# A change to a kernel

A Trainium2 kernel in raw Bass. Each change is traced through the code before it is run; then its result is given, and at the end why.

## The inputs

From the reference program:

~~~python
D_MODEL = 1024
BATCH = 1
SEQ = 512
DEPTH = 2
CHUNK = 64
MEM_LEN = 256
N_MIXERS = 2
N_A = (DEPTH + 1) // 2
N_B = DEPTH // 2
D_LRU = D_MODEL // 2
LRU_BLOCKS = 8
LRU_BLK = D_LRU // LRU_BLOCKS
CONV_WIDTH = 4
LRU_C = 8.0
FOX_HEADS = 8
FOX_HD = 64
FOX_WIDTH = FOX_HEADS * FOX_HD
Q_BLOCK = 128
XA_HEADS = 4
XA_HD = 128
XA_WIDTH = XA_HEADS * XA_HD
D_FF = 4 * D_MODEL
EPS = 1e-6
NEG_INF = -1e30
D_RWKV = D_MODEL // 2
HEAD_SIZE = 64
N_HEADS = D_RWKV // HEAD_SIZE
D_DECAY_LORA = max(32, int(round(1.8 * D_MODEL ** 0.5 / 32)) * 32)
D_AAA_LORA = max(32, int(round(1.8 * D_MODEL ** 0.5 / 32)) * 32)
D_MV_LORA = max(32, int(round(0.7 * D_MODEL ** 0.5 / 32)) * 32)
D_GATE_LORA = max(32, int(round(0.6 * D_MODEL ** 0.8 / 32)) * 32)
D_POOL = D_MODEL // 2
POOL_WINDOWS = (2, 4, 8, 16)
N_POOL_GROUPS = len(POOL_WINDOWS)
POOL_GROUP = D_POOL // N_POOL_GROUPS
D_FF_2 = ((8 * D_MODEL // 3 + 255) // 256) * 256
N_IN = N_SHIFT + D_POOL + 2 * D_MODEL
def setup_inputs(seed=0):
    out = dict(first_inputs(seed))
    for name, value in second_inputs(seed + 1).items():
        if name != "x":
            out[name + "_2"] = value
    return out
def setup_inputs(seed=0):
    import zlib
    import numpy as np
    out = dict(_drawn_inputs(seed))
    spreads = {}
    factors = {'norm_mem': 8.0,
     'xa_q_gain': 8.0,
     'xa_k_gain': 8.0,
     'b_rgate': 8.0,
     'b_igate': 8.0,
     'fox_q_gain': 8.0,
     'fox_k_gain': 8.0,
     'norm1_g_2': 3.423,
     'v_down_2': 5.148,
     'mu_v_2': 8.0,
     'w_up_2': 8.0,
     'a0_2': 8.0,
     'a_up_2': 3.713,
     'v0_2': 41.435,
     'v_up_2': 5.525,
     'k_k_2': 35.336,
     'k_a_2': 5.481,
     'r_k_2': 2.855,
     'lnx_g_2': 7.761,
     'lnx_b_2': 64.0,
     'pool_scale_2': 5.754,
     'norm2_g_2': 7.276}
    for name, (base, spread) in spreads.items():
        noise = np.random.default_rng([zlib.crc32(name.encode()), seed]).standard_normal(out[name].shape)
        drawn = base * np.exp(spread * noise) if base else spread * noise
        out[name] = __import__('jax').numpy.asarray(drawn.astype(out[name].dtype))
    for name, factor in factors.items():
        out[name] = (out[name] * factor).astype(out[name].dtype)
    return out
~~~

## The kernel

This version passes the check below. Parts that the changes do not touch are left out, as marked.

~~~python
from contextlib import ExitStack
import concourse.bass as bass
from concourse import mybir
F32 = mybir.dt.float32
F32R = mybir.dt.float32r
ALU = mybir.AluOpType
ACT = mybir.ActivationFunctionType
AX = mybir.AxisListType
P = 128
D = 1024
T = 512
KT = D // P
NT = T // P
# ... lines 14 to 18 left out
HD = 64
XA_H = 4
CH = 64
# ... lines 22 to 34 left out
WIDE = SLAB + FOX_H
# ... lines 36 to 55 left out
    tiles = [
        [("norm_mix", 16), ("norm_mem", 16), ("norm_mlp", 16), ("conv_w", 16), ("conv_b", 4), ("b_rgate", 4),
         ("b_igate", 4), ("lru_lambda", 4), ("xa_q_gain", 2), ("xa_k_gain", 2), ("fox_q_gain", 1),
         ("fox_k_gain", 1), ("c_2", 8), ("final_g_2", 8), ("norm1_g_2", 16)],
        [("norm2_g_2", 16), ("w0_2", 8), ("a0_2", 8), ("v0_2", 4), ("k_k_2", 8), ("k_a_2", 8), ("r_k_2", 8),
         ("lnx_g_2", 8), ("lnx_b_2", 8), ("pool_scale_2", 8), ("mu_shift_2", 30),
# ... lines 62 to 64 left out
    at = {}
    for i, tile in enumerate(tiles):
        row = 0
# ... lines 68 to 72 left out
class Plan:
# ... lines 74 to 78 left out
        self.bank, self.turn = [], []
        self.ring, self.at, self.uses, self.kept = list(range(BANKS)), 0, [0] * BANKS, {}
# ... lines 81 to 85 left out
        self.ring, self.at = self.ring[self.at:] + self.ring[:self.at] + [self.kept.pop(name)], 0
    def add(self, *key, kept=None):
        assert key not in self.job, key
        if kept:
            b = self.kept[kept]
        else:
            b = self.ring[self.at]
            self.at = (self.at + 1) % len(self.ring)
        self.bank.append(b)
        self.turn.append(self.uses[b])
        self.uses[b] += 1
        self.job[key] = self.n
        self.n += 1
    def pair(self, *key):
        for i in range(2):
            self.add(*key, i)
# ... lines 102 to 113 left out
        self.add(name, l, s, b, kept=kept)
# ... lines 115 to 135 left out
    def walk(self):
# ... lines 137 to 143 left out
        for l in range(2):
# ... lines 145 to 192 left out
            for c in range(CHUNKS1):
                for s in range(4):
                    self.slab_jobs("up", (l, c), s, 2)
                    if (c, s) == (0, 0):
                        self.add("ms", 2 * l + 1)
                self.lin("down", (l, c), 4)
        for l in range(2):
            for r in range(3) if l == 0 else ():
                self.add("mr", 1, r)
            self.add("ms", 4 + 2 * l)
# ... lines 203 to 223 left out
            self.pair("L", l, 0)
            self.pair("LT", l, 0)
            self.block("v2", l, 0, 1)
            for m in range(NT + 1):
                p = m - 1
# ... lines 229 to 235 stand in the diff
                    self.pair("Arb", l, p)
                    self.pair("S", l, p, 0)
                    self.block("z", l, p // 2, p % 2)
                    self.pair("U", l, p)
                    self.pair("Y", l, p)
                    break
                for n in range(len(LEVELS)):
                    self.pair("LM", l, m, n)
                    if whole(m, n):
                        self.add("TR", l, m, n)
                    else:
                        self.pair("TR", l, m, n)
                    if m and n == 0:
                        self.pair("WU", l, p)
                    if m and n == 1:
                        self.pair("NH", l, p)
                    if m and n == 2:
                        self.pair("Ark", l, p)
                        self.pair("Arb", l, p)
                    if m and n == 3:
                        self.pair("S", l, p, 1)
# ... lines 257 to 262 left out
                    self.pair("MLM", l, m, n)
                    if m == 0 and n == 0:
                        self.block("v2", l, 1, 0, kept="values")
                    if m == 0 and n == 3:
# ... lines 267 to 273 stand in the diff
                        self.pair("U", l, p)
                    if m and n == 3:
                        self.pair("Y", l, p)
                    if n == 4:
                        self.add("tok", l, m, 3)
                        self.pair("Akk", l, m)
                if m + 1 < NT:
                    self.pair("L", l, m + 1)
                    self.pair("LT", l, m + 1)
                self.pair("AkkV", l, m)
                self.add("TF", l, m)
                if m:
                    self.block("z", l, p // 2, p % 2, kept="pieces")
            for t in range(4):
                self.add("g", l, t)
            self.block("g0", (l, 0), 0, 0)
# ... lines 290 to 302 left out
            self.add("ms", 5 + 2 * l)
# ... lines 304 to 315 left out
        self.add("ms", 8)
# ... lines 317 to 324 left out
    def step(self, ins):
        self.mark(ins)
        self.settle()
    def settle(self):
        self.eng.wait_ge(self.sem, self.n)
def program(nc, d, out):
    plan = Plan()
    J = plan.job
    VEC = vector_rows()
    ctx = ExitStack()
    with ctx:
        def sb(name, shape, dt=F32, at=None):
            return (at or ctx).enter_context(nc.sbuf_tensor(name, shape, dt))
        def sem(name):
            return ctx.enter_context(nc.semaphore(name))
        psum = ctx.enter_context(nc.psum_tensor("psum", [P, BANKS, 512], F32))
# ... lines 341 to 358 left out
        upto = sb("upto", [P, P], F32R)
# ... lines 360 to 366 stand in the diff
        epst = sb("epst", [P, 2])
# ... lines 368 to 376 left out
        PC = sb("PC", [P, 4, T // CH])
# ... lines 378 to 386 left out
        g_first = sb("g_first", [P, KT])
# ... lines 388 to 394 stand in the diff
        e.close()
# ... lines 396 to 400 left out
        mo = sb("mo", [P, 2 * KT * T])
# ... lines 402 to 405 left out
        sb("between", [P, 9 * T], F32, e)
# ... lines 407 to 409 left out
        def carve(buf, off, *shape):
            n = 1
            for x in shape:
                n *= x
            assert off + n <= buf.shape[1], (off, shape)
            v = buf[:, off:off + n]
            names = "abcd"[:len(shape)]
            if len(shape) == 1:
                return v
            return v.rearrange(f"p ({' '.join(names)}) -> p {' '.join(names)}",
                               **{k: s for k, s in zip(names, shape)})
        B = 4 * T
        x_tok = carve(mo, 0, NT, D)
        mem_tok = carve(mo, NT * D, MT_, D)
        mem_sq = carve(mo, NT * D + MT_ * D, D)
        g_rows = carve(mo, NT * D + (MT_ + 1) * D, P)
        lvl2 = carve(rest, 4 * B + 16, 6, P)
        blockm = carve(rest, 4 * B + 16 + 6 * P, 7, P)
        zeros, causal, strict, tri = (carve(rest, 82 * P + i * P, P) for i in range(4))
# ... lines 429 to 440 left out
        ada_rows = [carve(mo, 2 * B, 3, T), carve(rest, B + 9 * T, 3, T)]
# ... lines 442 to 445 left out
        U = carve(rest, o, 4, T + 3)
# ... lines 447 to 464 left out
        x_sq = carve(mo, 0, 4, T)
        mem_part = [slice(4, 8), slice(0, 4)]
        memh, meml = ([x[:, part, :].rearrange("p a (b n) -> p (a b) n", b=2) for part in mem_part] for x in (mh, ml))
        kn, qn, x_sq1 = carve(mo, 0, 4, T), carve(mo, 2 * B, 4, T), carve(mo, 3 * B, 4, T)
        m_sq1, m_rs1 = carve(mo, B, 4, MEM), carve(mo, B + 4 * MEM, 4, MEM)
        R2, K2, A2, KK, BON = (carve(rest, (1 + i) * B, 4, T) for i in range(5))
        o = 6 * B
        GL = carve(rest, o, 2, T)
        ST = carve(rest, o + 2 * T, 3, 4, HD)
# ... lines 474 to 481 left out
        SG, C2, X1, X2 = (carve(mo, i * B, 4, T) for i in range(4))
        Q = 8 * P
        LT, MT, T1 = (carve(mo, i * T, 2, 4, CH) for i in (0, 1, 3))
# ... lines 485 to 491 stand in the diff
        KhT = carve(mo, 7 * Q + T, T)
        HS = carve(mo, 7 * Q + T, 2, 4, HD)
        def ring_scratch(l):
            r = raw[:, 1 - plan.slab["g0", (l, 0), 0] % 2, :, :].rearrange("p k n -> p (k n)")
            wu = carve(r, 0, 8, P)
            return wu, wu[:, :, 0:HD], carve(r, Q, 4, P), [VU, carve(r, Q + T, T)]
        mixed = [K2[:, t, :] for t in range(4)] + [A2[:, t, :] for t in range(4)]
        Z = [K2[:, :, t * P:(t + 1) * P] for t in range(4)]
        pool_sum = carve(mo, 7 * Q, 2, T)
        o_val = carve(ho, 0, KT, T)
        o_tok = carve(mo, 0, NT, D)
        made = {}
        def S(name):
            if name not in made:
                made[name] = ctx.enter_context(nc.semaphore(name))
            return made[name]
# ... lines 508 to 529 left out
        def bank(job):
            return psum[:, plan.bank[job], :]
        def ready(eng, job, more=0):
            eng.wait_ge(written, job + 1 + more)
        def evacuated(eng, job, more=0):
            eng.wait_ge(bank_read[plan.bank[job]], plan.turn[job] + 1 + more)
# ... lines 536 to 553 left out
        def bc(m, n=4):
            return m.rearrange("p (a b) -> p a b", a=1).to_broadcast([P, n, m.shape[1]])
# ... lines 556 to 577 left out
        def _(sp):
# ... lines 579 to 593 left out
            for dst, src in vector_loads[0][1::2]:
                sp.dma_start(dst, src).then_inc(s_vec[0], 16)
# ... lines 596 to 598 left out
            def slab(g, src, K=KT, n=SLAB, more=0):
                if g >= 2:
                    sp.wait_ge(raw_used, g - 1 + more)
                dst = raw_wide[:, :, :] if n == WIDE else raw[:, g % 2, 0:K, 0:n]
                sp.dma_start(dst, src).then_inc(landed[g % 2], 16)
# ... lines 604 to 606 left out
            for l in range(2):
                if l == 0:
# ... lines 609 to 612 left out
                    for dst, src in vector_loads[1]:
                        sp.dma_start(dst, src).then_inc(s_vec[1], 16)
# ... lines 615 to 682 left out
        def _(pool):
# ... lines 684 to 687 left out
            pool.affine_select(out=ident[:, :], in_=zeros, compare_op=ALU.not_equal, fill=1.0, base=0,
                               pattern=[[-1, P]], channel_multiplier=1).then_inc(s_const, 1)
            pool.wait_ge(s_const, 2)
            q.step(pool.memset(blockm[:, :, :], 1.0))
# ... lines 692 to 710 left out
            q.step(pool.memset(keep[:, 0:T:CH], 0.0))
            q.step(pool.affine_select(out=causal, in_=zeros, compare_op=ALU.is_ge, fill=-1e30, base=0,
                                      pattern=[[-1, P]], channel_multiplier=1))
            q.step(pool.memset(tri, 1.0))
            q.step(pool.affine_select(out=tri, in_=tri, compare_op=ALU.is_ge, fill=0.0, base=0,
                                      pattern=[[1, P]], channel_multiplier=-1))
            q.step(pool.memset(pick, 0.0))
            for i in range(4):
                q.step(pool.affine_select(out=pick, in_=pick, compare_op=ALU.not_equal, fill=-1.0, base=-32 * i,
                                          pattern=[[-1, FOX_H]], channel_multiplier=1))
            for i in range(7):
                b = 2 ** i
                m = blockm[:, i, :].rearrange("p (a b) -> p a b", b=b)
                q.step(pool.affine_select(out=m, in_=m, compare_op=ALU.is_ge, fill=0.0, base=0,
                                          pattern=[[-b, P // b], [0, b]], channel_multiplier=1))
                q.step(pool.affine_select(out=m, in_=m, compare_op=ALU.is_ge, fill=0.0, base=b - 1,
                                          pattern=[[b, P // b], [0, b]], channel_multiplier=-1))
# ... lines 728 to 736 stand in the diff
                q.step(pool.affine_select(out=lvl2[:, i, :], in_=lvl2[:, i, :], compare_op=ALU.is_gt, fill=0.0, base=0,
                                          pattern=[[-1, P]], channel_multiplier=1))
            pool.tensor_tensor(lvl[:, :, :], lvl2[:, :, 0:CH], lvl2[:, :, CH:P], ALU.add).then_inc(s_const, 1)
# ... lines 740 to 760 left out
            def windows(l):
                ready(pool, J["Y", l, NT - 1, 1])
# ... lines 763 to 775 left out
            for l in range(2):
# ... lines 777 to 794 left out
                pool.tensor_tensor(K2, K2, C2, ALU.mult).then_inc(S("rows_decayed"), 1)
                pool.wait_ge(S("keys_decayed"), 2 * l + 2)
                pool.wait_ge(S("rows_decayed"), 2 * l + 1)
                pool.memset(MB, 0.0).then_inc(S("mb_zero"), 1)
                pool.wait_ge(S("values"), l + 1)
                pool.tensor_tensor(R2, R2, X1, ALU.mult).then_inc(S("rows_decayed"), 1)
# ... lines 801 to 804 left out
        def _(act):
# ... lines 806 to 820 left out
            def free(ins, job):
                ins.then_inc(bank_read[plan.bank[job]], 1)
# ... lines 823 to 873 left out
            def attention(name, l, units, base, parts, cols, o, between=None, fill=None):
                for i in range(units + STORE):
                    u = i - STORE
                    if u >= 0:
                        j = J[name + "_o", l, u]
                        ready(act, j)
                        dst, src = o(u, bank(j))
                        act.activation(dst, src, ACT.Copy).then_inc(S("att_hi"), 1)
                    if i < units:
                        act.wait_ge(S("att_max"), base + i + 1)
# ... lines 884 to 904 left out
            for dst, src in vector_loads[0][0::2]:
                act.dma_start(dst, src).then_inc(s_vec[0], 16)
# ... lines 907 to 944 left out
            for l in range(2):
# ... lines 946 to 953 left out
                if l == 0:
# ... lines 955 to 1005 left out
                    act.activation(U[:, :, 0:T], RB, ACT.Tanh, scale=-1.0).then_inc(S("lru_tanh"), 1)
# ... lines 1007 to 1014 left out
                    act.activation(U[:, :, 0:T], U[:, :, 0:T], ACT.Sqrt, scale=0.25).then_inc(S("lru_root"), 1)
# ... lines 1016 to 1035 left out
                else:
# ... lines 1037 to 1049 left out
                    def turned(name, dst, gain, tiles=range(4)):
                        for t in tiles:
                            j = J[name, t]
                            ready(act, j)
                            act.activation(dst[:, t, :], bank(j), ACT.Copy, scale=gain).then_inc(S("turned_hi"), 1)
# ... lines 1055 to 1177 left out
            for l in range(2):
# ... lines 1179 to 1239 left out
                WU, NU, WT, VT = ring_scratch(l)
                def token_major(m, x, dst):
                    j = J["tok", l, m, x]
                    ready(act, j)
                    free(act.activation(dst, bank(j), ACT.Copy), j)
                def four(j):
                    return bank(j)[:, 0:4 * CH].rearrange("p (t n) -> p t n", t=4)
                def turned_left(m):
                    for i in range(2):
                        j = J["LT", l, m, i]
                        ready(act, j)
                        free(act.activation(LT[:, i, :, :], four(j), ACT.Copy), j)
                def level(m, n):
# ... lines 1253 to 1257 left out
                    for c in range(0 if whole(m, n) else 2):
                        j = J["TR", l, m, n, c]
                        ready(act, j)
                        free(act.activation(MT[:, c, :, :], four(j), ACT.Copy), j)
                def keys_and_values(m):
                    for c in range(2):
                        s = slice(CH * c, CH * c + CH)
                        j = J["AkkV", l, m, c]
                        ready(act, j)
                        free(act.activation(KA[s, 1, :], bank(j)[s, :], ACT.Copy), j)
                def inverse(m):
                    j = J["TF", l, m]
                    ready(act, j)
                    p = bank(j).rearrange("p (t n) -> p t n", t=4)
                    for i in range(2):
                        for c in range(2):
                            s = slice(CH * c, CH * c + CH)
                            ins = act.activation(MB[s, 4 * i:4 * i + 4, s], p[CH * i:CH * i + CH, :, s], ACT.Copy)
                    free(ins, j)
                def keys_values_solved(m):
                    for i in range(2):
                        j = J["WU", l, m, i]
                        ready(act, j)
                        p = bank(j).rearrange("p (j n) -> p j n", j=4)
# ... lines 1282 to 1290 stand in the diff
                        act.wait_ge(S("gs_made"), (2 * NT - 1) * l + 2 * m + c + 1)
                        p = bank(j).rearrange("p (x j n) -> p x j n", x=2, j=4)
                        free(act.activation(HS[:, c, :, :], p[:, 1, :, :], ACT.Copy), j)
                def z_out(t):
                    j = J["z", l, t // 2, t % 2]
# ... lines 1296 to 1307 stand in the diff
                for m in range(NT):
                    level(m, 0)
# ... lines 1310 to 1331 left out
                    token_major(m, 0, KA[:, 0, :])
                    token_major(m, 1, BT)
                    if m:
                        act.wait_ge(S("state"), (4 * NT - 2) * l + 4 * m)
                    token_major(m, 2, KhT)
                    token_major(m, 3, VT[m % 2])
                    if m + 1 < NT:
                        turned_left(m + 1)
                    keys_and_values(m)
                    inverse(m)
                    if m:
                        z_out(m - 1)
                keys_values_solved(NT - 1)
                keys_turned(NT - 1)
                state_inputs(NT - 1)
                z_out(NT - 1)
                y_out(NT - 1)
                for i in range(2):
                    evacuated(act, J["Y", l, NT - 1, i])
                for t in range(4):
                    act.activation(GQ[:, t, :], R2[:, t, :], ACT.Square).then_inc(S("gn_sq"), 1)
# ... lines 1353 to 1361 left out
                for t in range(4):
                    act.wait_ge(S("ya_gated"), 4 * l + t + 1)
                    act.activation(mh[:, t, :], R2[:, t, :], ACT.Copy).then_inc(S("ya_hi"), 1)
# ... lines 1365 to 1461 left out
        def _(dve):
            q = Seq(dve, S("dve_seq"))
            def free(ins, job):
                ins.then_inc(bank_read[plan.bank[job]], 1)
# ... lines 1466 to 1568 left out
            def attention(name, l, units, base, width, factor, o, between=None, fill=None):
                for i in range(units + STORE):
# ... lines 1571 to 1582 left out
                    if u >= 0:
                        j = J[name + "_o", l, u]
                        dve.wait_ge(S("att_hi"), base + u + 1)
# ... lines 1586 to 1939 left out
            for l in range(2):
# ... lines 1941 to 1967 left out
                for t in range(4):
                    dve.tensor_scalar(KK[:, t, :], K2[:, t, :], V("k_k_2", 4 * l + t), None, ALU.mult).then_inc(S("kk_raw"), 1)
# ... lines 1970 to 1975 left out
                before_tiles(0, "r2", 0, R2)
# ... lines 1977 to 1988 left out
                dve.tensor_tensor(A2, X2, KK, ALU.mult).then_inc(S("b_made"), 1)
                dve.wait_ge(S("b_made"), l + 1)
                dve.wait_ge(S("decays"), 3 * l + 3)
                dve.tensor_tensor(A2, A2, C2, ALU.mult).then_inc(S("keys_decayed"), 1)
                dve.tensor_tensor(KK, KK, SG, ALU.mult).then_inc(S("keys_decayed"), 1)
                for b in range(2):
                    before_part("r2", 1, b, V("mu_shift_2", m0 + 2 + b), R2[:, 2 + b, :])
                lo(plan.slab["v2", l, 1])
                v_dst = VD if l else V2
                q.mark(dve.tensor_copy(PC[:, :, :], X1[:, :, CH - 1:T:CH]))
                q.mark(dve.memset(ST[:, 0, :, :], 0.0))
                q.settle()
                before_part("v2", 0, 0, V("mu_shift_2", m0 + 8), v_dst[:, 0, :])
                WU, NU, WT, VT = ring_scratch(l)
                def keys_scaled():
                    dve.wait_ge(S("rate_scaled"), 4 * l + 4)
                    q.step(dve.tensor_tensor(K2, X2, K2, ALU.mult))
                def bonus_in(t):
                    dve.scalar_tensor_tensor(X2[:, t, :], R2[:, t, :], V("r_k_2", 4 * l + t), K2[:, t, :], ALU.mult, ALU.mult)\
# ... lines 2008 to 2012 left out
                def bonus():
                    for t in range(4):
# ... lines 2015 to 2028 stand in the diff
                        ready(dve, j)
# ... lines 2030 to 2036 stand in the diff
                    for i in range(2):
# ... lines 2038 to 2040 left out
                        new = ST[a, (cc + 1) % 3, :, :]
# ... lines 2042 to 2046 left out
                def inverse_start(m):
                    for i in range(2):
                        j = J["L", l, m, i]
                        ready(dve, j)
                        free(dve.tensor_tensor(T1[:, i, :, :], pc4(j), bc(lvl[:, 0, :]), ALU.mult), j)
                    for i in range(2):
                        evacuated(dve, J["L", l, m, i])
                        dve.tensor_tensor(MM[m % 2][:, :, i, :], bc(ident2[:, :]), T1[:, i, :, :], ALU.subtract)\
                           .then_inc(S("inv_start"), 1)
                def level_left(m, n):
                    for c in range(2):
                        j = J["LM", l, m, n, c]
                        ready(dve, j)
                        free(dve.tensor_tensor(T1[:, c, :, :], pc4(j), bc(lvl[:, 1 + n, :]), ALU.mult), j)
                def level_right(m, n):
                    for i in range(2):
                        j = J["MLM", l, m, n, i]
                        ready(dve, j)
                        free(dve.tensor_tensor(MM[m % 2][:, :, i, :], MM[m % 2][:, :, i, :], pc4(j), ALU.subtract), j)
                def state_factors(m):
                    for c in state_chunks(m):
# ... lines 2068 to 2070 left out
                        dve.tensor_tensor(GS[:, c, :, :], bc(ident2[:, :]), p[:, 0, :, :], ALU.subtract)\
                           .then_inc(S("gs_made"), 1)
                def values_new(m):
                    for i in range(2):
                        j = J["U", l, m, i]
                        ready(dve, j)
                        free(dve.tensor_tensor(NU[:, 4 * i:4 * i + 4, :], WU[:, 4 * i:4 * i + 4, HD:P],
# ... lines 2078 to 2159 left out
                for t in range(7):
# ... lines 2161 to 2165 left out
                    if 1 <= t < 5:
                        evacuated(dve, J["gr", l, t - 1])
                        dve.tensor_tensor(R2[:, t - 1, :], R2[:, t - 1, :], BON[:, t - 1, :], ALU.add).then_inc(S("ya_gated"), 1)
# ... lines 2169 to 2292 left out
        def _(pe):
            todo = [0]
            def start(*key, c=0, jobs=0):
                j = J[key]
                assert j == todo[0], (key, j, todo)
                todo[0] += 1
                if plan.turn[j]:
                    pe.wait_ge(bank_read[plan.bank[j]], plan.turn[j] + (jobs // BANKS) * c)
                return bank(j)
            def done(ins):
                ins.then_inc(written, 1)
# ... lines 2304 to 2307 left out
            def ahead(*key):
                j = J[key]
                if plan.turn[j]:
                    pe.wait_ge(bank_read[plan.bank[j]], plan.turn[j])
                return bank(j)
# ... lines 2313 to 2462 left out
            def attention(name, l, units, base, scores, turn, values, between=None, fill=None):
                for i in range(units + VALUES):
# ... lines 2465 to 2467 left out
                    if 0 <= u < units:
                        if u == 0:
                            idle_products(10 if l else 6, name + "_t", l, u)
                        pe.wait_ge(S("att_probs"), base + u + 1)
# ... lines 2472 to 2529 left out
            for l in range(2):
# ... lines 2531 to 2590 left out
                else:
# ... lines 2592 to 2641 left out
                    half = [slice(0, HD), slice(HD, P)]
# ... lines 2643 to 2731 left out
            for l in range(2):
# ... lines 2733 to 2764 left out
                half = [slice(0, HD), slice(HD, P)]
# ... lines 2766 to 2772 left out
                WU, NU, WT, VT = ring_scratch(l)
# ... lines 2774 to 2781 left out
                linear("r2", l, 1, h, only=1)
                linear("v2", l, 0, h, only=0)
# ... lines 2784 to 2798 stand in the diff
                    src = (KK, A2, K2, V2)[x]
                    if (m, x) == (0, 3):
                        pe.wait_ge(S("values"), l + 1)
                    p = start("tok", l, m, x)
                    for t in range(4):
                        part, left = p[:, t * P:(t + 1) * P], src[:, t, m * P:(m + 1) * P]
                        if x == 3:
                            ins = pe.matmul(part, left, cent[:, :], start=True, stop=True)
                        else:
                            ins = pe.transpose(part, left, ident[:, :])
                    done(ins)
                def keys_times_values(m):
# ... lines 2811 to 2814 left out
                    for t in range(4):
                        for i in range(2):
                            for c in range(2):
                                s = chunk[c]
                                ins = pe.matmul(p[c][s, head(i, t)], AK[s, i, t, :], VT[m % 2][s, head(i, t)], start=True, stop=True)
                                if (t, i) == (3, 1):
                                    done(ins)
                def squares_of(name, m, left, right):
                    p = [start(name, l, m, i) for i in range(2)]
                    for t in range(4):
                        for c in range(2):
                            for i in range(2):
                                a, s = half[i], slice(m * P + CH * c, m * P + CH * c + CH)
                                ins = pe.matmul(p[i][chunk[c], t * CH:(t + 1) * CH], left[a, t, s], right[a, t, s],
                                                start=True, stop=True)
                                if (t, c) == (3, 1):
                                    done(ins)
# ... lines 2832 to 2836 left out
                def turned(m, n):
                    p = [start("TR", l, m, n, c) for c in range(2)]
                    for t in range(4):
                        for i in range(2):
                            for c in range(2):
                                ins = pe.matmul(p[c][half[i], t * CH:(t + 1) * CH], MM[m % 2][chunk[c], t, i, :], ident2[chunk[c], :],
# ... lines 2843 to 2845 left out
                def level_left(m, n):
# ... lines 2847 to 2853 left out
                    for t in range(4):
                        for i in range(2):
                            for c in range(2):
                                ins = pe.matmul(p[c][half[i], t * CH:(t + 1) * CH], LT[chunk[c], i, t, :], MM[m % 2][chunk[c], t, i, :],
# ... lines 2858 to 2864 left out
                def level_right(m, n):
# ... lines 2866 to 2872 left out
                    for t in range(4):
                        for c in range(2):
                            for i in range(2):
                                ins = pe.matmul(p[i][chunk[c], t * CH:(t + 1) * CH], MT[half[i], c, t, :], T1[half[i], c, t, :],
# ... lines 2877 to 2879 left out
                def inverse_turned(m):
                    for i in range(2):
                        evacuated(pe, J["MLM", l, m, len(LEVELS) - 1, i])
                    p = start("TF", l, m)
                    for t in range(4):
                        ins = pe.transpose(p[:, t * P:(t + 1) * P], MM[m % 2][:, t, :, :].rearrange("p i n -> p (i n)"), ident[:, :])
                    done(ins)
                def solve(m):
                    evacuated(pe, J["TF", l, m])
# ... lines 2889 to 2891 left out
                    for i in range(2):
                        p = start("WU", l, m, i)
                        for t in range(4):
# ... lines 2895 to 2906 stand in the diff
                        for i in range(2):
                            evacuated(pe, J["WU", l, m, i])
# ... lines 2909 to 2911 left out
                    for t in ts:
                        g = slice(t * HD, (t + 1) * HD)
                        w = slice(4 * HD + t * HD, 4 * HD + (t + 1) * HD)
                        for i in range(2):
                            for c in cs:
                                s = chunk[c]
                                pe.matmul(p[c][half[i], g], WU[s, 4 * i + t, 0:HD], BT[s, head(i, t)], start=True, stop=True)
                        for i in range(2):
                            for c in cs:
                                s = chunk[c]
                                pe.matmul(p[c][half[i], w], KhT[s, head(i, t)], VT[m % 2][s, head(i, t)], start=True, stop=False)
                        for i in range(2):
                            for c in cs:
                                s = chunk[c]
                                ins = pe.matmul(p[c][half[i], w], BT[s, head(i, t)], WU[s, 4 * i + t, HD:P],
# ... lines 2927 to 2930 left out
                def state_step(m, c):
# ... lines 2932 to 2936 left out
                    for t in range(4):
                        for i in range(2):
                            a = half[i]
                            ins = pe.matmul(p[i][a, t * HD:(t + 1) * HD], GS[a, c, t, :], ST[a, cc % 3, t, :], start=True, stop=True)
# ... lines 2941 to 2947 stand in the diff
                        for c in range(2):
                            for i in range(2):
                                a, s = half[i], chunk[c]
                                ins = pe.matmul(p[i][s, t * HD:(t + 1) * HD], WT[a, t, s], ST[a, (2 * m + c) % 3, t, :],
                                                start=True, stop=True)
                                if (t, c) == (3, 1):
                                    done(ins)
# ... lines 2955 to 2980 stand in the diff
                    linear_part(("z", l, t // 2, t % 2), t % 2, h, slice(0, T), range(a, b))
                squares_of("L", 0, KK, A2)
                squares_of("LT", 0, A2, KK)
                linear("v2", l, 0, h, only=1)
                for m in range(NT):
# ... lines 2986 to 2993 left out
                    if m:
                        solve_turned(m - 1)
                        z_part(m - 1, 0, 1)
# ... lines 2997 to 2999 left out
                    if m:
                        banks = state_inputs(m - 1, (0, 1))
                        z_part(m - 1, 1, 3)
# ... lines 3003 to 3006 left out
                    if m:
                        state_step(m - 1, 0)
                        z_part(m - 1, 3, 4)
                    level_left(m, 2)
                    if m == 0:
                        values_part(1, 4, 5)
# ... lines 3013 to 3020 stand in the diff
                    if m:
                        values_new(m - 1)
                        z_part(m - 1, 4, 5)
# ... lines 3024 to 3026 left out
                    if m:
                        state_step(m - 1, 1)
                        z_part(m - 1, 5, 6)
                    level_right(m, 3)
                    if m == 0:
                        values_part(1, 7, KT)
                    if m:
                        outputs(m - 1)
                    level_left(m, 4)
                    if m == 0:
                        for t in range(4):
                            pe.wait_ge(S("bonus_in"), 4 * l + t + 1)
# ... lines 3039 to 3042 left out
                        tokens(m, x)
                    level_right(m, 4)
                    tokens(m, 3)
                    squares_of("Akk", m, K2, KK)
                    if m + 1 < NT:
                        squares_of("L", m + 1, KK, A2)
                        squares_of("LT", m + 1, A2, KK)
                    keys_times_values(m)
                    inverse_turned(m)
                    if m:
                        z_part(m - 1, 6, KT)
# ... lines 3054 to 3062 stand in the diff
                values_new(m)
                outputs(m)
                pe.wait_ge(S("gate_latent"), 2 * l + 2)
                pe.wait_ge(s_lora, small + 96)
                p = [start("g", l, t) for t in range(4)]
                for t in range(4):
                    pe.matmul(p[t], GU[:, 0, t * P:(t + 1) * P], GL[:, 0, :], start=True, stop=False)
# ... lines 3070 to 3093 left out
                norm_banks = start("ms", ni), start("rb", ni)
# ... lines 3095 to 3167 left out
~~~

## The check

Each version is built for the chip and then run in the instruction-level simulator with its race detector on. The run must end, and the outputs must be finite and agree with the reference within bounds. A version can fail by a data race, a semaphore race, a deadlock, NaN or inf, wrong values, a read of memory that it has not written, or a refusal by the build. The simulator fills memory that was never written with NaN and refuses most reads of bytes that still belong to an earlier tile.

## Change 1, to the kernel above

~~~diff
--- before.py
+++ after.py
@@ -229,7 +229,7 @@
                 if m == NT:
                     self.give_bank("pieces")
                     self.pair("WU", l, p)
-                    self.add("WT", l, p)
+                    self.pair("WT", l, p)
                     self.pair("Ark", l, p)
                     for c in state_chunks(p):
                         self.add("NH", l, p, c)
@@ -267,7 +267,7 @@
                         self.give_bank("values")
                         self.block("v2", l, 1, 1, kept="pieces")
                     if m and n == 0:
-                        self.add("WT", l, p)
+                        self.pair("WT", l, p)
                     if m and n == 1:
                         self.pair("S", l, p, 0)
                     if m and n == 2:
@@ -360,7 +360,7 @@
         minus = sb("minus", [P, FOX_H], F32R)
         oner = sb("oner", [P, 1], F32R)
         strict2 = sb("strict2", [P, CH])
-        incl = sb("incl", [P, P])
+        incl2 = sb("incl2", [P, CH])
         lvl = sb("lvl", [P, 1 + len(LEVELS), CH])
         keep = sb("keep", [P, T])
         invc = sb("invc", [P, 4, 16])
@@ -388,7 +388,7 @@
         spare = sb("spare", [P, 8])
         half_b = sb("half_b", [P, 2, 4])
         half_nsp = sb("half_nsp", [P, 8])
-        sb("padding", [P, 40])
+        sb("padding", [P, 104])
         e = ExitStack()
         hh = sb("hh", [P, KT, T], F32R, e)
         hl = sb("hl", [P, KT, T], F32R, e)
@@ -485,7 +485,7 @@
         MB = carve(mo, 2 * Q, 8, P)
         MM = [carve(mo, i * T, 4, 2, CH) for i in (2, 6)]
         AK = GS = carve(mo, 7 * T, 2, 4, CH)
-        AR, AB = carve(mo, 4 * Q, 8, P), carve(mo, 5 * Q, 8, P)
+        AR, AB = carve(mo, 4 * Q, 8, CH), carve(mo, 5 * Q, 8, CH)
         GQ = carve(mo, 4 * Q, 4, T)
         KA = carve(mo, 6 * Q, 2, T)
         BT = carve(mo, 7 * Q, T)
@@ -728,9 +728,10 @@
             q.step(pool.tensor_tensor(ident2[:, :], ident[:, 0:HD], ident[:, HD:P], ALU.add))
             q.step(pool.affine_select(out=strict, in_=blockm[:, 6, :], compare_op=ALU.is_gt, fill=0.0, base=0,
                                       pattern=[[1, P]], channel_multiplier=-1))
-            q.step(pool.affine_select(out=incl[:, :], in_=blockm[:, 6, :], compare_op=ALU.is_ge, fill=0.0, base=0,
+            q.step(pool.tensor_tensor(strict2[:, :], strict[:, 0:CH], strict[:, CH:P], ALU.add))
+            q.step(pool.affine_select(out=strict, in_=blockm[:, 6, :], compare_op=ALU.is_ge, fill=0.0, base=0,
                                       pattern=[[1, P]], channel_multiplier=-1))
-            q.step(pool.tensor_tensor(strict2[:, :], strict[:, 0:CH], strict[:, CH:P], ALU.add))
+            q.step(pool.tensor_tensor(incl2[:, :], strict[:, 0:CH], strict[:, CH:P], ALU.add))
             for i in range(6):
                 q.step(pool.tensor_tensor(lvl2[:, i, :], blockm[:, i + 1, :], blockm[:, i, :], ALU.subtract))
             for i in range(6):
@@ -1282,9 +1283,10 @@
                         act.activation(WU[:, 4 * i:4 * i + 4, 0:HD], p[:, :, 0:HD], ACT.Copy)
                         free(act.activation(WU[:, 4 * i:4 * i + 4, HD:P], p[:, :, HD:P], ACT.Copy, scale=-1.0), j)
                 def keys_turned(m):
-                    j = J["WT", l, m]
-                    ready(act, j)
-                    free(act.activation(WT, bank(j).rearrange("p (j n) -> p j n", j=4), ACT.Copy), j)
+                    for c in range(2):
+                        j = J["WT", l, m, c]
+                        ready(act, j)
+                        free(act.activation(WT[:, :, CH * c:CH * c + CH], four(j), ACT.Copy), j)
                 def state_inputs(m):
                     for c in state_chunks(m):
                         j = J["NH", l, m, c]
@@ -1296,12 +1298,11 @@
                     ready(act, j)
                     free(act.activation(Z[t], bank(j).rearrange("p (a b) -> p a b", a=4), ACT.Copy), j)
                 def y_out(m):
-                    for i in range(2):
-                        j = J["Y", l, m, i]
+                    for c in range(2):
+                        j = J["Y", l, m, c]
                         ready(act, j)
-                        a = HD * i
-                        free(act.activation(R2[a:a + HD, :, m * P:(m + 1) * P],
-                                            bank(j)[a:a + HD, :].rearrange("p (j n) -> p j n", j=4), ACT.Copy), j)
+                        x = m * P + CH * c
+                        free(act.activation(R2[:, :, x:x + CH], four(j), ACT.Copy), j)
                 turned_left(0)
                 own_part("v2", 0, 1, c0 + 9, v_dst[:, 1, :])
                 hi(plan.slab["z", l, 0])
@@ -2015,14 +2016,8 @@
                         j = J["bon", l, t]
                         ready(dve, j)
                         free(dve.tensor_tensor(BON[:, t, :], bank(j), V2[:, t, :], ALU.mult), j)
-                def p4(j):
-                    return bank(j).rearrange("p (j n) -> p j n", j=4)
                 def pc4(j):
                     return bank(j)[:, 0:4 * CH].rearrange("p (j n) -> p j n", j=4)
-                def masked(name, m, i, dst, mask):
-                    j = J[name, l, m, i]
-                    ready(dve, j)
-                    free(dve.tensor_tensor(dst[:, 4 * i:4 * i + 4, :], p4(j), bc(mask[:, :]), ALU.mult), j)
                 def keys_masked(m):
                     for i in range(2):
                         j = J["Akk", l, m, i]
@@ -2030,7 +2025,9 @@
                         free(dve.tensor_tensor(AK[:, i, :, :], pc4(j), bc(strict2[:, :]), ALU.mult), j)
                 def rows_masked(m, name, dst):
                     for i in range(2):
-                        masked(name, m, i, dst, incl)
+                        j = J[name, l, m, i]
+                        ready(dve, j)
+                        free(dve.tensor_tensor(dst[:, 4 * i:4 * i + 4, :], pc4(j), bc(incl2[:, :]), ALU.mult), j)
                 def state_step(m, c):
                     cc = 2 * m + c
                     evacuated(dve, J["NH", l, m, c])
@@ -2784,15 +2781,6 @@
                 pe.wait_ge(S("keys_decayed"), 2 * l + 2)
                 half = [slice(0, HD), slice(HD, P)]
                 chunk = [slice(0, CH), slice(CH, P)]
-                def products(name, m, left, right):
-                    ms = slice(m * P, (m + 1) * P)
-                    p = [start(name, l, m, i) for i in range(2)]
-                    for t in range(4):
-                        for i in range(2):
-                            a = half[i]
-                            ins = pe.matmul(p[i][:, t * P:(t + 1) * P], left[a, t, ms], right[a, t, ms], start=True, stop=True)
-                            if t == 3:
-                                done(ins)
                 def head(i, t):
                     return slice((2 * t + i) * HD, (2 * t + i + 1) * HD)
                 def tokens(m, x):
@@ -2895,12 +2883,15 @@
                             ins = pe.matmul(p[:, t * P:(t + 1) * P], MB[:, 4 * i + t, :], KA[:, :, head(i, t)], start=True, stop=True)
                         done(ins)
                 def solve_turned(m):
-                    p = start("WT", l, m)
+                    p = [start("WT", l, m, c) for c in range(2)]
                     for t in range(4):
                         for i in range(2):
-                            ins = pe.matmul(p[half[i], t * P:(t + 1) * P], KA[:, 0, head(i, t)], MB[:, 4 * i + t, :],
-                                            start=True, stop=True)
-                    done(ins)
+                            for c in range(2):
+                                q = chunk[c]
+                                ins = pe.matmul(p[c][half[i], t * CH:(t + 1) * CH], KA[q, 0, head(i, t)], MB[q, 4 * i + t, q],
+                                                start=True, stop=True)
+                                if (t, i) == (3, 1):
+                                    done(ins)
                 def state_inputs(m, ts, p=None):
                     cs = state_chunks(m)
                     if p is None:
@@ -2941,7 +2932,8 @@
                             if t == 3:
                                 done(ins)
                 def values_new(m):
-                    evacuated(pe, J["WT", l, m])
+                    for c in range(2):
+                        evacuated(pe, J["WT", l, m, c])
                     pe.wait_ge(S("state"), (4 * NT - 2) * l + 4 * m + 2)
                     p = [start("U", l, m, i) for i in range(2)]
                     for t in range(4):
@@ -2955,26 +2947,32 @@
                 def outputs(m):
                     for i in range(2):
                         evacuated(pe, J["Ark", l, m, i])
-                    p = [start("Y", l, m, i) for i in range(2)]
+                    p = [start("Y", l, m, c) for c in range(2)]
+                    def o(t):
+                        return slice(t * CH, (t + 1) * CH)
                     for t in range(4):
-                        o = slice(t * P, (t + 1) * P)
                         for i in range(2):
-                            pe.matmul(p[i][half[i], o], VT[m % 2][:, head(i, t)], AR[:, 4 * i + t, :], start=(t == 0), stop=False)
+                            for c in range(2):
+                                q = chunk[c]
+                                pe.matmul(p[c][half[i], o(t)], VT[m % 2][q, head(i, t)], AR[q, 4 * i + t, :],
+                                          start=(t == 0), stop=False)
                     for t in range(4):
                         for c in range(2):
                             for i in range(2):
-                                a, x = half[i], t * P + CH * c
-                                pe.matmul(p[i][a, x:x + CH], ST[a, (2 * m + c) % 3, t, :],
+                                a = half[i]
+                                pe.matmul(p[c][a, o(t)], ST[a, (2 * m + c) % 3, t, :],
                                           R2[a, t, m * P + CH * c:m * P + CH * c + CH], start=False, stop=False)
                     for i in range(2):
                         evacuated(pe, J["U", l, m, i])
                         evacuated(pe, J["Arb", l, m, i])
                     for t in range(4):
-                        o = slice(t * P, (t + 1) * P)
                         for i in range(2):
-                            ins = pe.matmul(p[i][half[i], o], NU[:, 4 * i + t, :], AB[:, 4 * i + t, :], start=False, stop=(t == 3))
-                            if t == 3:
-                                done(ins)
+                            for c in range(2):
+                                q = chunk[c]
+                                ins = pe.matmul(p[c][half[i], o(t)], NU[q, 4 * i + t, :], AB[q, 4 * i + t, :],
+                                                start=False, stop=(t == 3))
+                                if (t, i) == (3, 1):
+                                    done(ins)
                 def values_part(w, a, b):
                     linear_part(("v2", l, 1, w), w, h, slice(0, T), range(a, b))
                 def z_part(t, a, b):
@@ -3013,8 +3011,8 @@
                     if m == 1:
                         pe.wait_ge(S("rows_decayed"), 2 * l + 2)
                     if m:
-                        products("Ark", m - 1, K2, R2)
-                        products("Arb", m - 1, A2, R2)
+                        squares_of("Ark", m - 1, K2, R2)
+                        squares_of("Arb", m - 1, A2, R2)
                     level_right(m, 2)
                     if m == 0:
                         values_part(1, 5, 6)
@@ -3054,9 +3052,9 @@
                 m = NT - 1
                 solve(m)
                 solve_turned(m)
-                products("Ark", m, K2, R2)
+                squares_of("Ark", m, K2, R2)
                 state_inputs(m, range(4))
-                products("Arb", m, A2, R2)
+                squares_of("Arb", m, A2, R2)
                 z_part(m, 0, 4)
                 state_step(m, 0)
                 z_part(m, 4, KT)
~~~

### Trace

1. Hunks in order.
   - Plan: `WT` becomes a pair, twice.
   - `incl [P,P]` becomes `incl2 [P,CH]`; `padding` goes from 40 to 104 words.
   - `AR`/`AB` shrink to `8, CH`.
   - Pool builds both masks through `strict`.
   - ACT `keys_turned` and `y_out` go per chunk `c`.
   - DVE drops `p4` and `masked`; `rows_masked` uses `pc4` and `incl2`.
   - PE drops `products`.
   - `solve_turned` goes to 64-row pieces.
   - `values_new` waits on two `WT` jobs.
   - `outputs` is indexed by chunk.
   - `Ark`/`Arb` go through `squares_of`.

2. Space. `incl` loses 64 words per partition and `padding` gains 64, so the sum is unchanged. `AR` covers 4Q to 4Q+512 and `AB` 5Q to 5Q+512, each inside its old 1024-word range. Closed.

3. Masks. Is `strict` overwritten before `strict2` has read it? The order is `strict` (is_gt), then `strict2` from its halves, then `strict` (is_ge), then `incl2`. Each is in `q.step`, which settles on the semaphore before the next. `blockm[:, 6, :]` is block diagonal by 64, so the sum of halves gives row p the causal row of its own chunk. `incl2` is fully written first. No printed line reads `strict` later. Closed.

4. `Ark`/`Arb`. `squares_of` writes `p[i][chunk[c], t*CH:...]` from `left[a, t, s]` and `right[a, t, s]`: for m=1, c=1, t=3, s is 192:256 and the output is partitions 64:128, columns 192:256. All 128 partitions by 256 columns are written, and `pc4(j)` reads exactly those. `AR[q, 4i+t, :]` thus holds keys of chunk c against rows of chunk c, masked j>=p. The dropped off-diagonal blocks were zero under `incl`. The two job keys per name are kept, and `done` still fires twice. Closed.

5. `WT`. `solve_turned` contracts `KA[q, 0, head]` (64x64) with `MB[q, 4i+t, q]` (64x64) into `p[c][half[i], t*CH:...]`. `inverse` writes just those diagonal blocks of `MB`, and the rest is memset to 0.0, so the product is unchanged. ACT puts `four(j)` into `WT[:, :, CH*c:CH*c+CH]`, [128,4,64] on both sides; `four` is defined before it in the same ACT scope. `values_new` waits for both evacuations before it reads `WT[a, t, s]`. The row tile is chunk c and the bank is `p[c]`, so each row tile keeps its own bank. Closed.

6. Job order. The tail plan is WU, WT pair, Ark, NH, Arb, S; PE runs `solve`, `solve_turned`, Ark, `state_inputs`, Arb, `state_step`. In the tile body `WT` stays where it was. `start` asserts `j == todo[0]`, and the two consecutive starts match the pair. The extra job rotates the later banks, but `start` still waits on `plan.turn[j]`. Some ACT call order is left out, so a slot cycle cannot be fully excluded; nothing printed shows one.

7. `outputs` values. Term 1 uses `VT[q]` and `AR[q]` into `p[c][half[i], o(t)]`, start at t=0. For each (c, i), that start clears the bits of bank `p[c]` on the 64 partitions of half i; t=1..3 then overwrite fresh columns. Term 2 adds the state product for chunk c, and term 3 adds `NU[q]` with `AB[q]`. The sums are those of the old version. `done` fires at (3,1) for c=0, then c=1; `y_out` reads `four(j)` over all partitions and writes R2 columns x:x+64 after term 2 read them. The key `J["Y", l, NT - 1, 1]` still exists. Arithmetic closed.

8. `outputs` placement in the array. Which row tile writes which bank?
   - Terms 1 and 3 contract over `q = chunk[c]`: row tile c, bank `p[c]`.
   - Term 2 contracts over `a = half[i]` (`ST[a, ...]`, `R2[a, ...]`): row tile i, also bank `p[c]`.
   So bank `p[0]` takes row tile 0 in term 1, rows 0 and 1 in term 2, and row 0 again in term 3. The old term 1 contracted over all 128 rows, and its term 2 put row tile i into `p[i]`.

9. Is anything between those writes ordering the row tiles? The end of term 1 is t=3: (i=1,c=0) is row 0, partitions 64:128, bank `p[0]`; (i=1,c=1) is row 1, bank `p[1]`. Term 2 at t=0 follows at once: (c=0,i=0) is row 0 into `p[0]` partitions 0:64, and (c=0,i=1) is row 1 into `p[0]` partitions 64:128. That last one meets term 1's row-0 write in the same bank and quadrants, two matmuls back. Within term 2 the i=0 and i=1 matmuls are neighbours, from different row tiles into one bank.
   No wait stands between terms 1 and 2. Before term 3 the waits are for `U` and `Arb` evacuations, which say nothing about term 2's own completion.

10. Does PE queue order save it? The Trainium skill's PSUM page says different row tiles cannot access one PSUM bank at the same time and that software must synchronise them; it measured an error or silently wrong sums for such writes in one bank and quadrant. The TensorE page says matmuls on distinct tiles run concurrently, yet start and end in program order. Here (row 1, columns 64:128) is busy with the c=1 matmul just before the term-2 one, which narrows the real overlap for that pair; the neighbours inside term 2 sit in different quadrants, which were measured clean for two different engines. So the collision on silicon is possible, not certain, but the rule about row tiles in one bank is broken without a semaphore.

11. How do the other half-row products choose banks? `turned`, `keys_times_values` and `state_inputs` use row chunk c with `p[c]`; `squares_of`, `level_right`, `state_step` and U use row half i with `p[i]`. `keys_times_values` even leaves half of each bank's partitions unread to keep to it. Only the new `outputs` mixes the two indices.

12. Weighing. Masks, shapes, space, plan order and sums close. The remaining fault is unsynchronised accumulation into each Y bank from both row tiles, met first at `outputs(0)`. The forecast is a PSUM race reported there; a pass remains possible if the detector takes PE program order as sufficient.

Verdict before the run: it fails with a data race (chance of passing: 40 in 100).

### Result

The version failed with a data race.

~~~text
PsumBankConflict: PSUM bank conflict (core 0): PE WRITE(psum) and the earlier PE WRITE(psum) both use PSUM bank 0, partitions 64-95, and nothing orders them: the earlier instruction is PE instruction #6499 and engine PE is only synchronized with PE instructions through #6457. PSUM collision: two Tensor Engine matmuls from different row tiles (stationary operands at SBUF partitions 0 and 64, tiling mode 64x64) write the same PSUM bank quadrant (partitions 64-127 and 64-127) without ordering. The PE array runs different row tiles of one tiling mode concurrently; on trn2 this is NRT error 1004 (PSUM_COLLISION) at 4 or more fp32 columns per matmul and silently wrong sums at 1-2 columns.
Prior Instruction I-15885 :  PE Matmult out=[dt.float32@psum_set+262336:[[4096, 64], [1, 64]]] in=[dt.float32@mo_set+4544:[[8192, 64], [1, 64]], dt.float32@rest_set+16064:[[16384, 64], [1, 64]]] start_tensor_calc=False stop_tensor_calc=False tile_size=(64, 64) tile_position=(0, 64) 
Current Instruction I-15888 :  PE Matmult out=[dt.float32@psum_set+262144:[[4096, 64], [1, 64]]] in=[dt.float32@rest_set+1050624:[[16384, 64], [1, 64]], dt.float32@rest_set+1061888:[[16384, 64], [1, 64]]] start_tensor_calc=False stop_tensor_calc=False tile_size=(64, 64) tile_position=(64, 64) 
~~~

## Trying a fix

Steps 8 and 9 found this fault. In `outputs`, I-15885 is term 1 at t=3, i=1, c=0: row tile 0, bank 0. I-15888 is term 2 at t=0, c=0, i=1: row tile 64, the same quadrants. One wait before the state products with i != c orders the unlike row tiles.

~~~diff
--- before.py
+++ after.py
@@ -2959,8 +2959,7 @@
                     for t in range(4):
                         for c in range(2):
-                            for i in range(2):
-                                a = half[i]
-                                pe.matmul(p[c][a, o(t)], ST[a, (2 * m + c) % 3, t, :],
-                                          R2[a, t, m * P + CH * c:m * P + CH * c + CH], start=False, stop=False)
+                            a = half[c]
+                            pe.matmul(p[c][a, o(t)], ST[a, (2 * m + c) % 3, t, :],
+                                      R2[a, t, m * P + CH * c:m * P + CH * c + CH], start=False, stop=False)
                     for i in range(2):
                         evacuated(pe, J["U", l, m, i])
@@ -2971,7 +2970,14 @@
                                 q = chunk[c]
                                 ins = pe.matmul(p[c][half[i], o(t)], NU[q, 4 * i + t, :], AB[q, 4 * i + t, :],
-                                                start=False, stop=(t == 3))
-                                if (t, i) == (3, 1):
-                                    done(ins)
+                                                start=False, stop=(t == 3 and i == c))
+                    ins.then_inc(S("y_near"), 1)
+                    pe.wait_ge(S("y_near"), NT * l + m + 1)
+                    for t in range(4):
+                        for c in range(2):
+                            a = half[1 - c]
+                            ins = pe.matmul(p[c][a, o(t)], ST[a, (2 * m + c) % 3, t, :],
+                                            R2[a, t, m * P + CH * c:m * P + CH * c + CH], start=False, stop=(t == 3))
+                            if t == 3:
+                                done(ins)
                 def values_part(w, a, b):
                     linear_part(("v2", l, 1, w), w, h, slice(0, T), range(a, b))
~~~

Before the wait, bank `p[c]` takes row tile c only; after it, row tile 1-c only. Each region still receives all three terms, and `done` fires for c=0 and then c=1, after every write of that bank. `y_near` counts one per call, up to 2*NT. Chunk 0's evacuation overwrites `R2` columns that chunk 1 does not read. The new risks are the total of semaphores, whose other users are partly left out, and a second fault hidden behind the first. A pass is likely. Chance of passing: 84 in 100.

The patched version passed the check.

The pass confirms that the message's conflict is gone and that the check finds no second fault behind it; the patched version was not run on a chip. The patch cures the fault and keeps the whole change. The state products with i != c now follow the third term, and PE waits for that term's completion before them. No other printed product mixes the two indices.

## Why change 1 failed

PE queue order alone does not keep two row tiles of one tiling mode from writing one bank and quadrant at the same time; where both write there, a wait that implies the first write's completion, or an explicit drain, has to. The rule is on the Trainium skill's PSUM page, which measured error 1004 at four or more fp32 columns. These matmuls have 64, so a chip could meet the collision too if the two overlap in time.

Before the change, terms one and three contracted over 128 rows and the state term put half i into `p[i]`, so no Y bank met two 64-row tiles.

This kernel on a chip: not run.

The trace in hindsight. The forecast of a race was right, and steps 8 and 9 decided it.

Step 9 is false in "two matmuls back": the order is (i=1,c=0), (i=1,c=1), (c=0,i=0), (c=0,i=1), so the clash is three back.

Step 10 is false in "just before the term-2 one": the (c=0,i=0) matmul stands between.

The result settles step 12's doubt whether PE program order would satisfy the detector: it does not. Step 9's other gap, term 2 to term 3, is real as well: (t=3,c=1,i=0) uses row tile 0 in `p[1]`, and the third term's (t=0,i=0,c=1) uses row tile 1 there, on the same partitions. The patched version closes both gaps with one wait, because it moves the state products with i != c behind the third term. Step 6 rested partly on left-out ACT order.

To carry over. When a matmul is split into pieces on different row tiles, whether or not they accumulate, list for every piece the row tile of its operands and the bank and quadrants it writes. If one bank × quadrant gets two row tiles of one tiling mode, look for a wait on PE between them that implies the earlier write's completion, or an explicit drain.
